# A change to a kernel

A Trainium2 kernel in Tile. Each change is traced through the code before it is run; then its result is given, and at the end why.

## The inputs

From the reference program:

~~~python
D_MODEL = 2048
BATCH = 1
SEQ = 256
DEPTH = 2
MIX_WIDTH = D_MODEL
A_HEAD_DIM = 64
A_WIDTH = 3 * D_MODEL // 8
A_Q_HEADS = A_WIDTH // A_HEAD_DIM
A_KV_HEADS = A_Q_HEADS // 3
A_GROUP = A_Q_HEADS // A_KV_HEADS
A_KV_WIDTH = A_KV_HEADS * A_HEAD_DIM
WINDOW = 128
ATTN_BLOCK = 128
ROPE_THETA = 500000.0
ROT_DIM = A_HEAD_DIM // 4
B_WIDTH = D_MODEL // 4
B_CONV_WIDTH = 31
C_HEAD_DIM = 128
C_HEADS = (MIX_WIDTH - A_WIDTH - B_WIDTH) // C_HEAD_DIM
C_WIDTH = C_HEADS * C_HEAD_DIM
C_CONV_WIDTH = 4
CHUNK = 64
EPS = 1e-6
MAX_POS_OFFSET = 4096
COL_SPLITS = (A_WIDTH, A_KV_WIDTH, A_KV_WIDTH, A_WIDTH,
              2 * B_WIDTH, B_WIDTH,
              3 * C_WIDTH, C_HEADS, C_HEADS, C_WIDTH)
IN_COLS = sum(COL_SPLITS)
kernel_name = "hybrid_swa_conformer_gdn_parallel"
_drawn_inputs = setup_inputs
def setup_inputs(seed: int = 0) -> dict:
    key = jax.random.key(seed)
    ks = jax.random.split(key, 24)
    nrm = jax.random.normal
    x = nrm(ks[0], (BATCH, SEQ, D_MODEL), jnp.float32)
    offset = jax.random.randint(ks[1], (BATCH, 1), 0, MAX_POS_OFFSET, dtype=jnp.int32)
    positions = (offset + jnp.arange(SEQ, dtype=jnp.int32)[None, :]).astype(jnp.int32)
    norm_w = 1.0 + 0.02 * nrm(ks[2], (DEPTH, D_MODEL))
    w_in = nrm(ks[3], (DEPTH, D_MODEL, IN_COLS)) * D_MODEL ** -0.5
    q_norm_w = 1.0 + 0.02 * nrm(ks[4], (DEPTH, A_HEAD_DIM))
    k_norm_w = 1.0 + 0.02 * nrm(ks[5], (DEPTH, A_HEAD_DIM))
    sinks = nrm(ks[6], (DEPTH, A_Q_HEADS))
    b_conv_w = nrm(ks[7], (DEPTH, B_CONV_WIDTH, B_WIDTH)) * B_CONV_WIDTH ** -0.5
    b_conv_b = 0.02 * nrm(ks[8], (DEPTH, B_WIDTH))
    b_ln_w = 1.0 + 0.02 * nrm(ks[9], (DEPTH, B_WIDTH))
    b_ln_b = 0.02 * nrm(ks[10], (DEPTH, B_WIDTH))
    b_pw_w = nrm(ks[11], (DEPTH, B_WIDTH, B_WIDTH)) * B_WIDTH ** -0.5
    b_pw_b = 0.02 * nrm(ks[12], (DEPTH, B_WIDTH))
    c_conv_w = nrm(ks[13], (DEPTH, C_CONV_WIDTH, 3 * C_WIDTH)) * C_CONV_WIDTH ** -0.5
    c_a_log = jnp.log(jax.random.uniform(ks[14], (DEPTH, C_HEADS), minval=1.0, maxval=16.0))
    dt = jnp.exp(jax.random.uniform(ks[15], (DEPTH, C_HEADS),
                                    minval=math.log(1e-3), maxval=math.log(1e-1)))
    c_dt_bias = dt + jnp.log(-jnp.expm1(-dt))
    c_onorm_w = 1.0 + 0.02 * nrm(ks[16], (DEPTH, C_HEAD_DIM))
    w_out = nrm(ks[17], (DEPTH, MIX_WIDTH, D_MODEL)) * MIX_WIDTH ** -0.5
    return {"x": x, "positions": positions, "norm_w": norm_w, "w_in": w_in,
            "q_norm_w": q_norm_w, "k_norm_w": k_norm_w, "sinks": sinks,
            "b_conv_w": b_conv_w, "b_conv_b": b_conv_b, "b_ln_w": b_ln_w,
            "b_ln_b": b_ln_b, "b_pw_w": b_pw_w, "b_pw_b": b_pw_b,
            "c_conv_w": c_conv_w, "c_a_log": c_a_log, "c_dt_bias": c_dt_bias,
            "c_onorm_w": c_onorm_w, "w_out": w_out}
def setup_inputs(seed=0):
    import zlib
    import numpy as np
    out = dict(_drawn_inputs(seed))
    spreads = {}
    factors = {'norm_w': 3.141,
     'q_norm_w': 8.0,
     'k_norm_w': 8.0,
     'sinks': 15.795,
     'b_conv_b': 5.644,
     'b_ln_w': 8.0,
     'b_ln_b': 8.0,
     'b_pw_b': 7.192,
     'c_onorm_w': 5.515}
    for name, (base, spread) in spreads.items():
        noise = np.random.default_rng([zlib.crc32(name.encode()), seed]).standard_normal(out[name].shape)
        drawn = base * np.exp(spread * noise) if base else spread * noise
        out[name] = __import__('jax').numpy.asarray(drawn.astype(out[name].dtype))
    for name, factor in factors.items():
        out[name] = (out[name] * factor).astype(out[name].dtype)
    return out
~~~

## The kernel

This version passes the check below. Parts that the changes do not touch are left out, as marked.

~~~python
import math
from contextlib import ExitStack
import concourse.bass as bass
import concourse.tile as tile
from concourse import mybir
from concourse._compat import with_exitstack
F32 = mybir.dt.float32
F32R = mybir.dt.float32r
I32 = mybir.dt.int32
AF = mybir.ActivationFunctionType
ALU = mybir.AluOpType
AX = mybir.AxisListType
PSUM = bass.MemoryType.PSUM
DRAM = bass.MemoryType.DRAM
P = 128
T = 256
D = 2048
KT = D // P
DEPTH = 2
EPS = 1e-6
HA, HKV, DA = 12, 4, 64
HC, DC = 6, 128
BT = 4
KB = 31
KC = 4
QA0, KA0, VA0, ZA0 = 0, 768, 1024, 1280
UB0, ZB0 = 2048, 3072
QC0, KC0, VC0 = 3584, 4352, 5120
BA0, ZC0 = 5888, 5900
NEG = -1.0e30
MAGIC = 12582912.0
TWO_PI = 2.0 * math.pi
# ... lines 33 to 35 left out
PI_LOW = 3.1415925
INV_FREQ = [500000.0 ** (-(2.0 * j) / 16.0) for j in range(8)]
class Background:
    def __init__(self):
        self.chain, self.fill = [], []
    def pump(self, budget):
        for tasks in (self.chain, self.fill):
            while budget > 0 and tasks:
                try:
                    budget -= next(tasks[0])
                except StopIteration:
                    tasks.pop(0)
    def run_chain(self):
        while self.chain:
            for _ in self.chain.pop(0):
                pass
    def drain(self):
        self.pump(1e30)
@with_exitstack
def hybrid_trunk(ctx: ExitStack, tc: tile.TileContext, x, positions, norm_w, w_in, q_norm_w,
# ... lines 56 to 58 left out
    V, S, G, PE = nc.vector, nc.scalar, nc.gpsimd, nc.tensor
    const = ctx.enter_context(tc.tile_pool(name="const", bufs=1))
    wp = ctx.enter_context(tc.tile_pool(name="wp", bufs=4))
    xp = ctx.enter_context(tc.tile_pool(name="xp", bufs=1))
    mp = ctx.enter_context(tc.tile_pool(name="mp", bufs=1))
    cp = ctx.enter_context(tc.tile_pool(name="cp", bufs=2))
    dp = ctx.enter_context(tc.tile_pool(name="dp", bufs=1, space=DRAM))
    pacc = ctx.enter_context(tc.tile_pool(name="pacc", bufs=3, space=PSUM))
    pmx = ctx.enter_context(tc.tile_pool(name="pmx", bufs=5, space=PSUM))
    uid = [0]
    def nm(s):
        uid[0] += 1
        return f"{s}_{uid[0]}"
    def big(shape, s, dt=F32):
        return mp.tile(shape, dt, tag="big", bufs=NBIG, name=nm(s))
    def mid(shape, s, dt=F32):
        return mp.tile(shape, dt, tag="mid", bufs=NMID, name=nm(s))
    def prj(shape, s, dt=F32):
        return mp.tile(shape, dt, tag=s, bufs=2, name=nm(s))
    def sml(shape, s, dt=F32):
        return mp.tile(shape, dt, tag="sml", bufs=NSML, name=nm(s))
    def cmp_(shape, s, dt=F32):
        return cp.tile(shape, dt, tag=s, bufs=2, name=nm(s))
    def bank(shape, s):
        return pmx.tile(shape, F32, tag="mx", name=nm(s))
    NBIG, NMID, NSML, WB = 10, 4, 9, 3
    def show(name, ap):
        if dbg is not None and name in dbg:
            nc.sync.dma_start(dbg[name], ap)
    ident = const.tile([P, P], F32, name="ident")
    G.memset(ident, 0.0)
    G.affine_select(out=ident, in_=ident, pattern=[[-1, P]], compare_op=ALU.not_equal, fill=1.0,
                    base=0, channel_multiplier=1)
    ones = const.tile([P, P], F32, name="ones")
    G.memset(ones, 1.0)
    onesr = const.tile([P, P], F32R, name="onesr")
    V.tensor_copy(onesr, ones)
    ucum = const.tile([P, P], F32, name="ucum")
    G.affine_select(out=ucum, in_=ones, pattern=[[1, P]], compare_op=ALU.is_ge, fill=0.0, base=0,
                    channel_multiplier=-1)
    lstr = const.tile([P, P], F32R, name="lstr")
    tmpc = const.tile([P, P], F32, name="tmpc")
    G.affine_select(out=tmpc, in_=ones, pattern=[[-1, P]], compare_op=ALU.is_gt, fill=0.0, base=0,
                    channel_multiplier=1)
    V.tensor_copy(lstr, tmpc)
    mask16 = const.tile([P, 4, 2, 16], F32, name="mask16")
    G.memset(mask16, 0.0)
    G.memset(mask16[:, :, 1, :], 1.0)
    G.affine_select(out=mask16, in_=mask16, pattern=[[-32, 4], [0, 2], [0, 16]],
                    compare_op=ALU.is_ge, fill=0.0, base=0, channel_multiplier=1)
    G.affine_select(out=mask16, in_=mask16, pattern=[[32, 4], [0, 2], [0, 16]],
                    compare_op=ALU.is_ge, fill=0.0, base=15, channel_multiplier=-1)
    amask = const.tile([P, 2, P], F32, name="amask")
    G.memset(amask, 0.0)
    G.affine_select(out=amask[:, 0, :], in_=amask[:, 0, :], pattern=[[1, P]],
                    compare_op=ALU.is_gt, fill=NEG, base=0, channel_multiplier=-1)
    G.affine_select(out=amask[:, 1, :], in_=amask[:, 1, :], pattern=[[-1, P]],
                    compare_op=ALU.is_ge, fill=NEG, base=0, channel_multiplier=1)
    mean_b = const.tile([P, P], F32, name="mean_b")
    G.memset(mean_b, 1.0 / 512.0)
    expo = const.tile([P, 2, 64], F32, name="expo")
    G.memset(expo[:, 0, :], -0.5)
    G.memset(expo[:, 1, :], 0.5)
    def power(dst, src, half, n):
        e = expo[:, half, :n]
        if len(src.shape) == 3:
            e = e.rearrange("p (a b) -> p a b", a=src.shape[1])
        G.tensor_tensor(dst, src, e, ALU.pow)
    prow = const.tile([66, P], F32, name="prow")
    for r0, a, r in ((0, norm_w, 32), (32, b_conv_b, 8), (40, b_ln_w, 8), (48, b_ln_b, 8),
                     (56, b_pw_b, 8), (64, c_onorm_w, 2)):
        S.dma_start(prow[r0:r0 + r, :], a.rearrange("l (k p) -> (l k) p", p=P))
    brow = mid([DEPTH * KB, 512], "brow")
    S.dma_start(brow, b_conv_w.rearrange("l k c -> (l k) c"))
    crow = [big([DEPTH * KC, 9 * P], "crow") for _ in range(2)]
    for i in range(2):
        S.dma_start(crow[i], c_conv_w.rearrange("l k c -> (l k) c")[:, 9 * P * i:9 * P * (i + 1)])
    qkw = const.tile([P, 2, DEPTH, DA], F32, name="qkw")
    S.dma_start(qkw[:, 0], q_norm_w.partition_broadcast(P))
    S.dma_start(qkw[:, 1], k_norm_w.partition_broadcast(P))
    snk = const.tile([P, DEPTH, HA], F32, name="snk")
    S.dma_start(snk, sinks.partition_broadcast(P))
    alog = const.tile([P, DEPTH, HC], F32, name="alog")
    S.dma_start(alog, c_a_log.partition_broadcast(P))
    dtb = const.tile([P, DEPTH, HC], F32, name="dtb")
    S.dma_start(dtb, c_dt_bias.partition_broadcast(P))
    posi = const.tile([P, 2], I32, name="posi")
    S.dma_start(posi, positions.rearrange("o (t p) -> p (o t)", p=P), allow_slow_non_contiguous=True)
    prm = const.tile([P, 66], F32, name="prm")
    cbt = const.tile([P, BT, DEPTH * KB], F32, name="cbt")
    cct = const.tile([P, 18, DEPTH * KC], F32, name="cct")
# ... lines 150 to 164 left out
    cs = const.tile([P, 2, 2, 8], F32, name="cs")
# ... lines 166 to 174 left out
        for which, shift in ((0, math.pi / 2), (1, 0.0)):
# ... lines 176 to 187 left out
    def stage(parts, n):
        st = wp.tile([P, 8 * 268], F32, tag="st", bufs=3, name=nm("st"))
        v = st[:, :8 * n].rearrange("p (k c) -> p k c", k=8)
        for c0, src in parts:
            nc.sync.dma_start(v[:, :, c0:c0 + src.shape[2]], src)
        return v
    def split(v):
        k, n = v.shape[1], v.shape[2]
        hi = wp.tile([P, 4 * 268], F32R, tag="wh", bufs=WB, name=nm("wh"))
        lo = wp.tile([P, 4 * 268], F32R, tag="wl", bufs=WB, name=nm("wl"))
        hi = hi[:, :k * n].rearrange("p (k c) -> p k c", k=k)
        lo = lo[:, :k * n].rearrange("p (k c) -> p k c", k=k)
        S.activation(hi, v, AF.Copy)
        V.tensor_tensor(lo, v, hi.bitcast(F32), ALU.subtract)
        return hi, lo
    bg = Background()
    BUD = {"ub": 1.2, "va": 1.3, "c": 0.5, "a": 1.2, "g": 1.2, "out": 1.3}
    ACT_TAPS = 3
    IMM = True
    def mm3(acc, wh, wl, ah, al, first, last):
        PE.matmul(acc, wh, ah, start=first, stop=False, skip_group_check=True)
        PE.matmul(acc, wh, al, start=False, stop=False, skip_group_check=True)
        PE.matmul(acc, wl, ah, start=False, stop=last, skip_group_check=True)
    def granules(parts_of):
        for s in range(2):
            v, = [stage(*parts_of(s))]
            for g in range(2):
                yield 8 * s + 4 * g, split(v[:, 4 * g:4 * g + 4, :])
    def channel_block(src, col, act, kind):
        acc = pacc.tile([P, 2, T], F32, tag="acc", name=nm("acc"))
        w = src.rearrange("(k p) c -> p k c", p=P)
        for k0, (hi, lo) in granules(
                lambda s: ([(0, w[:, 8 * s:8 * s + 8, col:col + 256])], 256)):
# ... lines 221 to 228 left out
    def token_block(src, cols, act, kind):
        n = sum(b for _, b in cols)
        accs = [pacc.tile([P, 512], F32, tag="acc", name=nm("acc")) for _ in range(2)]
        w = src.rearrange("(k p) c -> p k c", p=P)
        if n <= 268:
            def parts(s):
                r, c0 = [], 0
                for a, b in cols:
                    r.append((c0, w[:, 8 * s:8 * s + 8, a:a + b]))
                    c0 += b
                return r, n
            gr = granules(parts)
            step = 4
        else:
            col = cols[0][0]
            def gen():
                for s in range(4):
                    st = wp.tile([P, 8 * 268], F32, tag="st", bufs=3, name=nm("st"))
                    v = st[:, :2048].rearrange("p (k c) -> p k c", k=4)
                    nc.sync.dma_start(v, w[:, 4 * s:4 * s + 4, col:col + 512])
                    for g in range(2):
                        yield 4 * s + 2 * g, split(v[:, 2 * g:2 * g + 2, :])
            gr = gen()
            step = 2
        for k0, (hi, lo) in gr:
            for k in range(step):
                ah, al = act(k0 + k)
                for tb in range(2):
                    ts = slice(tb * P, (tb + 1) * P)
                    acc = accs[tb][:, :n]
                    f, e = k0 + k == 0, k0 + k == KT - 1
                    PE.matmul(acc, ah[:, ts], hi[:, k, :], start=f, stop=False)
                    PE.matmul(acc, ah[:, ts], lo[:, k, :], start=False, stop=False)
                    PE.matmul(acc, al[:, ts], hi[:, k, :], start=False, stop=e)
            bg.pump(BUD[kind])
        return accs
    xscr = dp.tile([KT // 2, P, 2 * T], F32, name="xscr")
    xh, xl, ssq = {}, {}, {}
    def set_x(l, i, xt):
        nc.sync.dma_start(xscr[i], xt.rearrange("p a t -> p (a t)"))
        for c in range(2):
            k = 2 * i + c
            nw = prm[:, l * KT + k:l * KT + k + 1]
            h = xp.tile([P, T], F32R, tag=f"xh{k}", name=nm("xh"))
            lo = xp.tile([P, T], F32R, tag=f"xl{k}", name=nm("xl"))
# ... lines 274 to 276 left out
        sq = mid([P, 2, T], "sq")
        S.activation(sq, xt, AF.Square)
        if i == 0:
            acc = cp.tile([P, 2, T], F32, tag="ssq", bufs=1, name=nm("ssq"))
# ... lines 281 to 284 left out
    def row_of(col, f, name):
        dg = mid([P, 2, P], "dg")
        for tb in range(2):
            V.tensor_scalar(dg[:, tb, :], ident, col[:, tb:tb + 1], f, ALU.mult, ALU.mult)
        ps = bank([P, T], "rowp")
        PE.matmul(ps, ones, dg.rearrange("p a t -> p (a t)"), start=True, stop=True)
        r = cp.tile([P, T], F32, tag=name, bufs=1, name=nm(name)) if name == "hrow" else \
            mid([P, T], name)
        V.tensor_copy(r, ps)
        return r
    def norm_scale(l):
        ps = bank([P, 2], "ssp")
        for tb in range(2):
            for c in range(2):
                PE.matmul(ps[:, tb:tb + 1], ssq[l][:, c, tb * P:(tb + 1) * P], ones[:, 0:1],
                          start=(c == 0), stop=(c == 1))
        m = cmp_([P, 2], "msq")
        V.tensor_scalar(m, ps, 1.0 / D, EPS, ALU.mult, ALU.add)
        rstd = cmp_([P, 2], "rstd")
        power(rstd, m, 0, 2)
        return rstd, row_of(rstd, 0.5, "hrow")
    def bc2(row):
        return row.unsqueeze(1).to_broadcast([P, 2, T])
    def half_silu(dst, hx):
        th = prj([P, 2, T], "th")
        S.activation(th, hx, AF.Tanh)
        V.scalar_tensor_tensor(dst, th, 1.0, hx, ALU.add, ALU.mult)
    def layer(l):
        win, wout = w_in[l], w_out[l]
        act = lambda k: (xh[k], xl[k])
        scale = {}
        def get_scale():
            if not scale:
                scale["rstd"], scale["hrow"] = norm_scale(l)
            return scale["rstd"], scale["hrow"]
        def proj(col, kind, z=None):
            acc = channel_block(win, col, act, kind)
            _, hrow = get_scale()
            if z is None:
                z = prj([P, 2, T], "z")
            V.tensor_tensor(z, acc, bc2(hrow), ALU.mult)
            return z
        res = {}
        bh = big([P, BT, T], "bh")
        for i in range(2):
            proj(UB0 + 256 * i, "ub", bh[:, 2 * i:2 * i + 2, :])
        for i in range(2):
            g = proj(UB0 + 512 + 256 * i, "ub")
            th = prj([P, 2, T], "th")
            S.activation(th, g, AF.Tanh)
            bi = bh[:, 2 * i:2 * i + 2, :]
            V.scalar_tensor_tensor(bi, th, 1.0, bi, ALU.add, ALU.mult)
        show(f"bh{l}", bh)
        bg.fill.append(mixer_b(l, bh, res))
        accs = token_block(win, [(VA0, 256), (BA0, 12)], act, "va")
        rstd, hrow = get_scale()
        va = mp.tile([P, 2, HKV, DA], F32, tag="va", bufs=1, name=nm("va"))
        ba = cmp_([P, 2, 2 * HC], "ba")
        for tb in range(2):
            S.activation(va[:, tb].rearrange("p h d -> p (h d)"), accs[tb][:, :256], AF.Copy,
                         scale=rstd[:, tb:tb + 1])
            S.activation(ba[:, tb, :], accs[tb][:, 256:268], AF.Copy, scale=rstd[:, tb:tb + 1])
        beta2, g = c_scalars(l, ba)
        show(f"g{l}", g)
        kT = big([P, HC, T], "ckT")
        ssk = cmp_([P, 2, HC], "ssk")
        ssqq = cmp_([P, 2, HC], "ssqq")
        def conv(ct, z, dst):
            ca = prj([P, 2, T], "ca")
            for c in range(2):
                w = cct[:, ct + c, l * KC:(l + 1) * KC]
                S.activation(ca[:, c, :], z[:, c, :], AF.Copy, scale=w[:, 3:4])
                for s in range(1, 4):
                    V.scalar_tensor_tensor(ca[:, c, s:], z[:, c, :T - s], w[:, 3 - s:4 - s],
                                           ca[:, c, s:], ALU.mult, ALU.add)
            half_silu(dst, ca)
        def sums(src, dst, h0):
            ps = bank([P, 2, 2, DC], "tsum")
            for c in range(2):
                for tb in range(2):
                    PE.transpose(ps[:, c, tb, :], src[:, h0 + c, tb * P:(tb + 1) * P], ident)
            for c in range(2):
                for tb in range(2):
                    junk = cmp_([P, DC], "junk")
                    S.activation(junk, ps[:, c, tb, :], AF.Square,
                                 accum_out=dst[:, tb, h0 + c:h0 + c + 1])
        qs = big([P, 2, HA, DA], "aqs")
        ks = mid([P, 2, HKV, DA], "aks")
        ssa = cmp_([P, 2, HA + HKV], "ssa")
        def qk_block(blk):
            accs = token_block(win, [(512 * blk, 512)], act, "a")
            for tb in range(2):
                r = rstd[:, tb:tb + 1]
                if blk == 0:
                    S.activation(qs[:, tb, 0:8, :].rearrange("p h d -> p (h d)"), accs[tb],
                                 AF.Copy, scale=r)
                else:
                    S.activation(qs[:, tb, 8:12, :].rearrange("p h d -> p (h d)"),
                                 accs[tb][:, :256], AF.Copy, scale=r)
                    S.activation(ks[:, tb].rearrange("p h d -> p (h d)"), accs[tb][:, 256:],
                                 AF.Copy, scale=r)
                sq = mid([P, 8, DA], "asq")
                S.activation(sq.rearrange("p h d -> p (h d)"), accs[tb], AF.Square, scale=r)
                V.tensor_reduce(ssa[:, tb, 8 * blk:8 * blk + 8], sq, AX.X, ALU.add)
        for i in range(3):
            z = proj(KC0 + 256 * i, "c")
            conv(6 + 2 * i, z, kT[:, 2 * i:2 * i + 2, :])
            sums(kT, ssk, 2 * i)
        sk = cmp_([P, 2, HC], "sk")
        V.tensor_scalar(sk, ssk, EPS, None, ALU.add)
        nk = cmp_([P, 2, HC], "nk")
        power(nk, sk, 1, 2 * HC)
        tj = cmp_([P, 2, HC], "tj")
        V.reciprocal(tj, sk)
        V.scalar_tensor_tensor(tj, tj, 0.5, beta2, ALU.mult, ALU.mult)
        qk_block(0)
        qT = big([P, HC, T], "cqT")
        for i in range(3):
            z = proj(QC0 + 256 * i, "c")
            conv(2 * i, z, qT[:, 2 * i:2 * i + 2, :])
            sums(qT, ssqq, 2 * i)
        qk_block(1)
        bg.chain.append(mixer_a(l, qs, ks, va, ssa, res))
        if IMM: bg.run_chain()
        vr = big([P, 2, HC, DC], "cvr")
        for i in range(3):
            z = proj(VC0 + 256 * i, "c")
            vt = mid([P, 2, T], "vt")
            conv(12 + 2 * i, z, vt)
            ps = bank([P, 2, 2, DC], "vtp")
            for c in range(2):
                for tb in range(2):
                    PE.transpose(ps[:, c, tb, :], vt[:, c, tb * P:(tb + 1) * P], ident)
            V.tensor_tensor(
                vr[:, :, 2 * i:2 * i + 2, :].rearrange("p t h d -> p h t d"), ps,
                nk[:, :, 2 * i:2 * i + 2].rearrange("p t h -> p h t").unsqueeze(3)
                .to_broadcast([P, 2, 2, DC]), ALU.mult)
        show(f"kT{l}", kT)
        show(f"qT{l}", qT)
        show(f"vr{l}", vr)
        bg.chain.append(mixer_c(l, qT, kT, vr, tj, g, ssqq, res))
        if IMM: bg.run_chain()
        y = {}
        for key, n, col, k0 in (("a", 6, ZA0, 0), ("b", 4, ZB0, 6), ("c", 6, ZC0, 10)):
            s = big([P, n, T], "s" + key)
            for i in range(n // 2):
                z = proj(col + 256 * i, "g")
                half_silu(s[:, 2 * i:2 * i + 2, :], z)
            bg.fill.append(gated(key, n, k0, s, res, y))
        bg.drain()
        for i in range(KT // 2):
            xt = xp.tile([P, 2, T], F32, tag="xt", bufs=3, name=nm("xt"))
            nc.scalar.dma_start(xt.rearrange("p a t -> p (a t)"), xscr[i])
            acc = channel_block(wout, 256 * i, lambda k: y[k], "out")
            V.tensor_tensor(xt, xt, acc, ALU.add)
            if l + 1 < DEPTH:
                set_x(l + 1, i, xt)
            else:
                ps = bank([P, 2, 2, P], "otp")
                for tb in range(2):
                    for c in range(2):
                        PE.transpose(ps[:, tb, c, :], xt[:, c, tb * P:(tb + 1) * P], ident)
                ot = mid([P, 2, 256], "ot")
                S.activation(ot, ps.rearrange("p t c q -> p t (c q)"), AF.Copy)
                nc.sync.dma_start(
                    out[0].rearrange("(t p) c -> p t c", p=P)[:, :, 256 * i:256 * i + 256], ot)
    def gated(key, n, k0, s, res, y):
        while key not in res:
            bg.chain and bg.pump(0.1)
        o = res.pop(key)
        yh = big([P, n, T], "yh", F32R)
        yl = big([P, n, T], "yl", F32R)
        for i in range(n // 2):
            cc = slice(2 * i, 2 * i + 2)
            V.tensor_tensor(s[:, cc, :], s[:, cc, :], o[:, cc, :], ALU.mult)
            S.activation(yh[:, cc, :], s[:, cc, :], AF.Copy)
            V.tensor_tensor(yl[:, cc, :], s[:, cc, :], yh[:, cc, :].bitcast(F32), ALU.subtract)
            for c in range(2):
                y[k0 + 2 * i + c] = (yh[:, 2 * i + c, :], yl[:, 2 * i + c, :])
            yield 1.2
    def mixer_b(l, h, res):
        acc = big([P, BT, T], "bacc")
        for k in range(KB - 1, -1, -1):
            s = KB - 1 - k
            on_act = s % ACT_TAPS == 1
            if on_act:
                pr = big([P, BT, T], "bpr")
            for i in range(BT):
                w = cbt[:, i, l * KB + k:l * KB + k + 1]
                if s == 0:
                    S.activation(acc[:, i, :], h[:, i, :], AF.Identity, scale=w,
                                 bias=prm[:, 32 + l * BT + i:33 + l * BT + i])
                elif on_act:
                    S.activation(pr[:, i, s:], h[:, i, :T - s], AF.Copy, scale=w)
                else:
                    V.scalar_tensor_tensor(acc[:, i, s:], h[:, i, :T - s], w, acc[:, i, s:],
                                           ALU.mult, ALU.add)
                    yield 0.38
            if on_act:
                V.tensor_tensor(acc[:, :, s:], acc[:, :, s:], pr[:, :, s:], ALU.add)
                yield 1.1
        show(f"bconv{l}", acc)
        s2 = mid([P, 2, T], "s2")
        V.tensor_tensor(s2, acc[:, 0:2, :], acc[:, 2:4, :], ALU.add)
        mu = bank([P, T], "mu")
        for c in range(2):
            PE.matmul(mu, mean_b, s2[:, c, :], start=(c == 0), stop=(c == 1))
        V.tensor_tensor(acc, acc, mu.unsqueeze(1).to_broadcast([P, BT, T]), ALU.subtract)
        yield 1.8
        sq = big([P, BT, T], "bsq")
        S.activation(sq, acc, AF.Square)
        V.tensor_tensor(sq[:, 0:2, :], sq[:, 0:2, :], sq[:, 2:4, :], ALU.add)
        ps = bank([P, 2], "bss")
        for tb in range(2):
            for c in range(2):
                PE.matmul(ps[:, tb:tb + 1], sq[:, c, tb * P:(tb + 1) * P], mean_b[:, 0:1],
                          start=(c == 0), stop=(c == 1))
        m = cmp_([P, 2], "bvar")
        V.tensor_scalar(m, ps, EPS, None, ALU.add)
        r = cmp_([P, 2], "brs")
        power(r, m, 0, 2)
        row = row_of(r, 1.0, "brow")
        yield 1.5
        V.tensor_tensor(acc, acc, row.unsqueeze(1).to_broadcast([P, BT, T]), ALU.mult)
        yield 1.1
        sh = big([P, BT, T], "bsh", F32R)
        sl = big([P, BT, T], "bsl", F32R)
        for i in range(BT):
            c = l * BT + i
            S.activation(acc[:, i, :], acc[:, i, :], AF.Identity, bias=prm[:, 48 + c:49 + c],
                         scale=prm[:, 40 + c:41 + c])
        for i in range(2):
            cc = slice(2 * i, 2 * i + 2)
            half_silu(acc[:, cc, :], acc[:, cc, :])
            S.activation(sh[:, cc, :], acc[:, cc, :], AF.Copy)
            V.tensor_tensor(sl[:, cc, :], acc[:, cc, :], sh[:, cc, :].bitcast(F32), ALU.subtract)
            yield 1.5
        w = b_pw_w[l].rearrange("(k p) c -> p k c", p=P)
        o = big([P, BT, T], "ob")
        for half in range(2):
            st = wp.tile([P, 8 * 268], F32, tag="st", bufs=3, name=nm("st"))
            v = st[:, :1024].rearrange("p (k c) -> p k c", k=4)
            nc.sync.dma_start(v, w[:, :, 256 * half:256 * half + 256])
            wh, wl = split(v)
            ps = bank([P, 2, T], "pwp")
            for c in range(2):
                for k in range(4):
                    cc = slice(c * P, (c + 1) * P)
                    mm3(ps[:, c, :], wh[:, k, cc], wl[:, k, cc], sh[:, k, :], sl[:, k, :],
                        c == 0 and k == 0, k == 3)
            for c in range(2):
                i = 2 * half + c
                S.activation(o[:, i, :], ps[:, c, :], AF.Identity,
                             bias=prm[:, 56 + l * BT + i:57 + l * BT + i])
            yield 1.5
        show(f"ob{l}", o)
        res["b"] = o
    def c_scalars(l, ba):
        beta2 = cmp_([P, 2, HC], "beta2")
        S.activation(beta2, ba[:, :, 0:HC], AF.Tanh, scale=0.5)
        V.tensor_scalar(beta2, beta2, 1.0, None, ALU.add)
        xa = cmp_([P, 2, HC], "xa")
        V.tensor_tensor(xa, ba[:, :, HC:], dtb[:, l].unsqueeze(1).to_broadcast([P, 2, HC]),
                        ALU.add)
        na = cmp_([P, 2, HC], "na")
# ... lines 550 to 556 left out
        e = cmp_([P, 2, HC], "ea")
        V.tensor_scalar(e, yv, 1.0, None, ALU.subtract)
        V.tensor_tensor(e, u, e, ALU.subtract)
        ry = cmp_([P, 2, HC], "rya")
        V.reciprocal(ry, yv)
# ... lines 562 to 564 left out
        g = cmp_([P, 2, HC], "ga")
        V.scalar_tensor_tensor(g, ln, -1.0, alog[:, l].unsqueeze(1).to_broadcast([P, 2, HC]),
                               ALU.mult, ALU.mult)
        return beta2, g
    def mixer_c(l, qT, kT, vr, tj, g, ssq_, res):
        gh = cmp_([P, 2, HC], "gh", F32R)
        V.tensor_copy(gh, g)
        gl = cmp_([P, 2, HC], "gl", F32R)
        V.tensor_tensor(gl, g, gh.bitcast(F32), ALU.subtract)
        e0 = big([P, HC, T], "e0")
        e1 = big([P, HC, P], "e1")
        tail = cmp_([P, HC], "tail")
        tp = bank([P, HC], "tailp")
        PE.matmul(tp, lstr, gh[:, 0, :], start=True, stop=False)
        PE.matmul(tp, lstr, gl[:, 0, :], start=False, stop=True)
        V.tensor_copy(tail, tp)
        for tb in range(2):
            gu = big([P, 2, HC, P], "gu", F32R)
            for i, gg in enumerate((gh, gl)):
                G.tensor_tensor(gu[:, i], gg[:, tb].bitcast(F32).unsqueeze(2).to_broadcast([P, HC, P]),
                                ucum.unsqueeze(1).to_broadcast([P, HC, P]), ALU.mult)
            for hh in range(2):
                hs = slice(3 * hh, 3 * hh + 3)
                ps = bank([P, 3, P], "dec")
                for i in range(2):
                    PE.matmul(ps.rearrange("p h t -> p (h t)"), lstr,
                              gu[:, i, hs, :].rearrange("p h t -> p (h t)"), start=(i == 0),
                              stop=(i == 1))
                S.activation(e0[:, hs, 0:P] if tb == 0 else e1[:, hs, :], ps, AF.Exp)
                if tb == 1:
                    ps = bank([P, 3, P], "dec")
# ... lines 596 to 599 left out
                    for h in range(3):
                        S.activation(e0[:, 3 * hh + h, P:], ps[:, h, :], AF.Exp,
                                     bias=tail[:, 3 * hh + h:3 * hh + h + 1])
                yield 0.2
        for tb, e in ((0, e0[:, :, 0:P]), (1, e1)):
            G.affine_select(out=e, in_=e, pattern=[[0, HC], [1, P]], compare_op=ALU.is_ge,
                            fill=0.0, base=0, channel_multiplier=-1)
        G.tensor_tensor(e0, e0, tj[:, 0, :].unsqueeze(2).to_broadcast([P, HC, T]), ALU.mult)
        G.tensor_tensor(e1, e1, tj[:, 1, :].unsqueeze(2).to_broadcast([P, HC, P]), ALU.mult)
        show(f"e0{l}", e0)
        yield 0.2
        kk0 = big([P, HC, T], "kk0")
        kq0 = big([P, HC, T], "kq0")
        k1 = big([P, HC, 2, P], "k1")
        for h in range(HC):
            ps = bank([P, 2, T], "gram")
            PE.matmul(ps[:, 0, :], kT[:, h, 0:P], kT[:, h, :], start=True, stop=True)
            PE.matmul(ps[:, 1, :], kT[:, h, 0:P], qT[:, h, :], start=True, stop=True)
            V.tensor_tensor(kk0[:, h, :], ps[:, 0, :], e0[:, h, :], ALU.mult)
            V.tensor_tensor(kq0[:, h, :], ps[:, 1, :], e0[:, h, :], ALU.mult)
            yield 0.7
        for h0 in range(0, HC, 2):
            ps = bank([P, 2, 2, P], "gram")
            for h in range(2):
                PE.matmul(ps[:, h, 0, :], kT[:, h0 + h, P:], kT[:, h0 + h, P:], start=True, stop=True)
                PE.matmul(ps[:, h, 1, :], kT[:, h0 + h, P:], qT[:, h0 + h, P:], start=True, stop=True)
            V.tensor_tensor(k1[:, h0:h0 + 2], ps,
                            e1[:, h0:h0 + 2, :].unsqueeze(2).to_broadcast([P, 2, 2, P]), ALU.mult)
            yield 0.7
        show(f"kk0{l}", kk0)
        yd = (kk0[:, :, 0:P], k1[:, :, 0, :])
        scr = dp.tile([8, 2, HC, 16, 16], F32, tag="scr", bufs=1, name=nm("scr"))
        for b in range(8):
            for tb in range(2):
                bs = slice(16 * b, 16 * b + 16)
                nc.sync.dma_start(scr[b, tb].rearrange("h j i -> j h i"), yd[tb][bs, :, bs])
        yb = sml([96, 16, 16], "yb")
# ... lines 637 to 641 left out
        G.memset(m16, 0.0)
        bt = big([P, 2 * HC, P], "bt")
        mk = mask16.rearrange("p a b c -> p (a b c)").unsqueeze(1).to_broadcast([P, HC, P])
        for tb in range(2):
            G.tensor_tensor(bt[:, tb * HC:(tb + 1) * HC, :], yd[tb], mk, ALU.mult)
        mb = sml([96, 16, 16], "mb")
        V.memset(mb, 0.0)
        V.memset(mb.rearrange("p j i -> p (j i)")[:, 0:256:17], 1.0)
        yield 0.3
        tmp = sml([96, 256], "tmp")
        for i in range(1, 16):
            t = tmp[:, :i * i].rearrange("p (c j) -> p c j", c=i)
            V.tensor_tensor(t, mb[:, :i, :i].rearrange("p j c -> p c j"),
                            yb[:, :i, i].unsqueeze(1).to_broadcast([96, i, i]), ALU.mult)
            V.tensor_reduce(mb[:, i, :i], t, AX.X, ALU.add, negate=True)
            yield 0.3
        mbt = sml([96, 16, 16], "mbt")
        V.tensor_copy(mbt, mb.rearrange("p j c -> p c j"))
        scr2 = dp.tile([2, 8, 2 * HC, 16, 16], F32, tag="scr2", bufs=1, name=nm("scr2"))
# ... lines 661 to 684 left out
        def yt(u, rows, cols):
            return yd[u // HC][rows, u % HC, cols]
# ... lines 687 to 732 left out
        for tb in range(2):
# ... lines 734 to 774 left out
        for h0 in range(0, HC, 2):
            ps = bank([P, 2, T], "cot")
            for h in range(2):
                for tb in range(2):
                    PE.transpose(ps[:, h, tb * P:(tb + 1) * P], os_[:, tb, h0 + h, :], ident)
            S.activation(o[:, h0:h0 + 2, :], ps, AF.Copy, scale=prm[:, 64 + l:65 + l])
            yield 0.2
        show(f"oc{l}", o)
        res["c"] = o
    def mixer_a(l, qs, ks, va, ssa, res):
        H = HA + HKV
        rr = cmp_([P, 2, H], "arr")
        V.tensor_scalar(rr, ssa, 1.0 / DA, EPS, ALU.mult, ALU.add)
        power(rr, rr, 0, 2 * H)
        for tb in range(2):
            V.tensor_tensor(qs[:, tb], qs[:, tb],
                            rr[:, tb, :HA].unsqueeze(2).to_broadcast([P, HA, DA]), ALU.mult)
            V.tensor_tensor(ks[:, tb], ks[:, tb],
                            rr[:, tb, HA:].unsqueeze(2).to_broadcast([P, HKV, DA]), ALU.mult)
            G.tensor_tensor(qs[:, tb], qs[:, tb],
                            qkw[:, 0, l].unsqueeze(1).to_broadcast([P, HA, DA]), ALU.mult)
            G.tensor_tensor(ks[:, tb], ks[:, tb],
                            qkw[:, 1, l].unsqueeze(1).to_broadcast([P, HKV, DA]), ALU.mult)
            yield 1.2
        for a, n in ((qs, HA), (ks, HKV)):
            x1, x2 = a[:, :, :, 0:8], a[:, :, :, 8:16]
            cb = cs[:, 0].unsqueeze(2).to_broadcast([P, 2, n, 8])
            sb = cs[:, 1].unsqueeze(2).to_broadcast([P, 2, n, 8])
            t = mid([P, 2, n, 8], "rt1")
            t2 = mid([P, 2, n, 8], "rt2")
            G.tensor_tensor(t, x2, sb, ALU.mult)
            G.tensor_tensor(t2, x1, sb, ALU.mult)
            G.tensor_tensor(x1, x1, cb, ALU.mult)
            G.tensor_tensor(x2, x2, cb, ALU.mult)
            G.tensor_tensor(x1, x1, t, ALU.subtract)
            G.tensor_tensor(x2, x2, t2, ALU.add)
        kd = big([P, 2, HKV, 2, DA], "kd")
        for tb in range(2):
            S.activation(kd[:, tb], ks[:, tb].unsqueeze(2).to_broadcast([P, HKV, 2, DA]), AF.Copy)
        show(f"qs{l}", qs)
        qT = big([P, HA // 2, T], "aqT")
        kT = big([P, HKV, T], "akT")
        for src, dst, n in ((qs, qT, HA // 2), (kd, kT, HKV)):
            v = src.rearrange("p t a d -> p t (a d)") if src is qs else \
                src.rearrange("p t h a d -> p t (h a d)")
            for i0 in range(0, n, 2):
                ps = bank([P, 2, T], "qkt")
                for i in range(2):
                    for tb in range(2):
                        PE.transpose(ps[:, i, tb * P:(tb + 1) * P],
                                     v[:, tb, (i0 + i) * P:(i0 + i + 1) * P], ident)
                S.activation(dst[:, i0:i0 + 2, :], ps, AF.Copy)
                yield 0.2
        mx = cmp_([P, HA, 2], "amx")
        nm_ = cmp_([P, HA, 2], "anm")
        den = cmp_([P, HA, 2], "aden")
        ex = cmp_([P, HA, 2], "aex")
        am = amask.rearrange("p a b -> p (a b)")
        o = big([P, HA // 2, T], "oa")
        for pr in range(HA // 2):
            s2 = []
            for r in range(2):
                h = 2 * pr + r
                kv = h // 3
                rs = slice(64 * r, 64 * r + 64)
                ps = bank([P, 384], "sc")
                PE.matmul(ps[:, 0:P], qT[rs, pr, 0:P], kT[rs, kv, 0:P], start=True, stop=True)
                PE.matmul(ps[:, P:], qT[rs, pr, P:], kT[rs, kv, :], start=True, stop=True)
                s = sml([P, 384], "sm")
                sk = snk[:, l, h:h + 1]
                V.tensor_tensor_reduce(s[:, 0:P], ps[:, 0:P], amask[:, 1, :], 1.0, sk, ALU.add,
                                       ALU.max, mx[:, h, 0:1])
                V.tensor_tensor_reduce(s[:, P:], ps[:, P:], am, 1.0, sk, ALU.add, ALU.max,
                                       mx[:, h, 1:2])
                s2.append(s)
                yield 0.8
            hs = slice(2 * pr, 2 * pr + 2)
            V.tensor_scalar(nm_[:, hs, :], mx[:, hs, :], -1.0, None, ALU.mult)
            V.tensor_tensor(ex[:, hs, :], nm_[:, hs, :],
                            snk[:, l, hs].unsqueeze(2).to_broadcast([P, 2, 2]), ALU.add)
            S.activation(ex[:, hs, :], ex[:, hs, :], AF.Exp)
            for r in range(2):
                h = 2 * pr + r
                for b, seg in ((0, slice(0, P)), (1, slice(P, 384))):
                    S.activation(s2[r][:, seg], s2[r][:, seg], AF.Exp, bias=nm_[:, h, b:b + 1],
# ... lines 860 to 899 left out
_INS = ['x', 'positions', 'norm_w', 'w_in', 'q_norm_w', 'k_norm_w', 'sinks', 'b_conv_w', 'b_conv_b',
        'b_ln_w', 'b_ln_b', 'b_pw_w', 'b_pw_b', 'c_conv_w', 'c_a_log', 'c_dt_bias', 'c_onorm_w',
        'w_out']
_OUTS = [((1, T, D), 'float32')]
def kernel(**inputs):
# ... lines 905 to 911 left out
    for name in _INS:
        a = _np.ascontiguousarray(inputs[name])
        arrays[f"in_{name}_dram"] = a
        args.append(nc.dram_tensor(f"in_{name}_dram", a.shape, _mybir.dt.from_np(a.dtype), kind="ExternalInput").ap())
    for i, (shape, dtype) in enumerate(_OUTS):
        dt = _mybir.dt.from_np(_np.dtype(dtype))
        args.append(nc.dram_tensor(f"out_{i}_dram", shape, dt, kind="ExternalOutput").ap())
# ... lines 919 to 921 left out
    got = tuple(r.results[0][f"out_{i}_dram"] for i in range(len(_OUTS)))
    return got[0]
~~~

## The check

Each version is built for the chip and then run in the instruction-level simulator with its race detector on. The run must end, and the outputs must be finite and agree with the reference within bounds. A version can fail by a data race, a semaphore race, a deadlock, NaN or inf, wrong values, a read of memory that it has not written, or a refusal by the build. The simulator fills memory that was never written with NaN and refuses most reads of bytes that still belong to an earlier tile. Tile gives a tile its slot at its first write; tiles of one tag take their slots in the order in which the code first writes them, while other ready work may be reordered; a deadlock over slots is found when the kernel is built.

## Change 1, to the kernel above

~~~diff
--- before.py
+++ after.py
@@ -73,6 +73,8 @@
         return mp.tile(shape, dt, tag="big", bufs=NBIG, name=nm(s))
     def mid(shape, s, dt=F32):
         return mp.tile(shape, dt, tag="mid", bufs=NMID, name=nm(s))
+    def bt_(shape, s, dt=F32):
+        return mp.tile(shape, dt, tag="bt", bufs=NB, name=nm(s))
     def prj(shape, s, dt=F32):
         return mp.tile(shape, dt, tag=s, bufs=2, name=nm(s))
     def sml(shape, s, dt=F32):
@@ -81,7 +83,7 @@
         return cp.tile(shape, dt, tag=s, bufs=2, name=nm(s))
     def bank(shape, s):
         return pmx.tile(shape, F32, tag="mx", name=nm(s))
-    NBIG, NMID, NSML, WB = 10, 4, 9, 3
+    NBIG, NB, NMID, NSML, WB = 9, 4, 3, 8, 3
     def show(name, ap):
         if dbg is not None and name in dbg:
             nc.sync.dma_start(dbg[name], ap)
@@ -97,7 +99,7 @@
     G.affine_select(out=ucum, in_=ones, pattern=[[1, P]], compare_op=ALU.is_ge, fill=0.0, base=0,
                     channel_multiplier=-1)
     lstr = const.tile([P, P], F32R, name="lstr")
-    tmpc = const.tile([P, P], F32, name="tmpc")
+    tmpc = prj([P, P], "ca")
     G.affine_select(out=tmpc, in_=ones, pattern=[[-1, P]], compare_op=ALU.is_gt, fill=0.0, base=0,
                     channel_multiplier=1)
     V.tensor_copy(lstr, tmpc)
@@ -325,7 +327,7 @@
             V.tensor_tensor(z, acc, bc2(hrow), ALU.mult)
             return z
         res = {}
-        bh = big([P, BT, T], "bh")
+        bh = bt_([P, BT, T], "bh")
         for i in range(2):
             proj(UB0 + 256 * i, "ub", bh[:, 2 * i:2 * i + 2, :])
         for i in range(2):
@@ -368,9 +370,6 @@
                     junk = cmp_([P, DC], "junk")
                     S.activation(junk, ps[:, c, tb, :], AF.Square,
                                  accum_out=dst[:, tb, h0 + c:h0 + c + 1])
-        qs = big([P, 2, HA, DA], "aqs")
-        ks = mid([P, 2, HKV, DA], "aks")
-        ssa = cmp_([P, 2, HA + HKV], "ssa")
         def qk_block(blk):
             accs = token_block(win, [(512 * blk, 512)], act, "a")
             for tb in range(2):
@@ -397,15 +396,11 @@
         tj = cmp_([P, 2, HC], "tj")
         V.reciprocal(tj, sk)
         V.scalar_tensor_tensor(tj, tj, 0.5, beta2, ALU.mult, ALU.mult)
-        qk_block(0)
         qT = big([P, HC, T], "cqT")
         for i in range(3):
             z = proj(QC0 + 256 * i, "c")
             conv(2 * i, z, qT[:, 2 * i:2 * i + 2, :])
             sums(qT, ssqq, 2 * i)
-        qk_block(1)
-        bg.chain.append(mixer_a(l, qs, ks, va, ssa, res))
-        if IMM: bg.run_chain()
         vr = big([P, 2, HC, DC], "cvr")
         for i in range(3):
             z = proj(VC0 + 256 * i, "c")
@@ -422,16 +417,31 @@
         show(f"kT{l}", kT)
         show(f"qT{l}", qT)
         show(f"vr{l}", vr)
-        bg.chain.append(mixer_c(l, qT, kT, vr, tj, g, ssqq, res))
-        if IMM: bg.run_chain()
+        for _ in mixer_c(l, qT, kT, vr, tj, g, ssqq, res):
+            pass
+        qs = big([P, 2, HA, DA], "aqs")
+        ks = mid([P, 2, HKV, DA], "aks")
+        ssa = cmp_([P, 2, HA + HKV], "ssa")
+        for blk in range(2):
+            qk_block(blk)
+        for _ in mixer_a(l, qs, ks, va, ssa, res):
+            pass
         y = {}
-        for key, n, col, k0 in (("a", 6, ZA0, 0), ("b", 4, ZB0, 6), ("c", 6, ZC0, 10)):
-            s = big([P, n, T], "s" + key)
+        for key, n, col, k0 in (("c", 6, ZC0, 10), ("a", 6, ZA0, 0), ("b", 4, ZB0, 6)):
+            new = bt_ if key == "b" else big
+            if key == "b":
+                bg.drain()
+            yh = new([P, n, T], "yh" + key, F32R)
+            yl = new([P, n, T], "yl" + key, F32R)
             for i in range(n // 2):
                 z = proj(col + 256 * i, "g")
-                half_silu(s[:, 2 * i:2 * i + 2, :], z)
-            bg.fill.append(gated(key, n, k0, s, res, y))
-        bg.drain()
+                half_silu(z, z)
+                cc = slice(2 * i, 2 * i + 2)
+                V.tensor_tensor(z, z, res[key][:, cc, :], ALU.mult)
+                S.activation(yh[:, cc, :], z, AF.Copy)
+                V.tensor_tensor(yl[:, cc, :], z, yh[:, cc, :].bitcast(F32), ALU.subtract)
+                for c in range(2):
+                    y[k0 + 2 * i + c] = (yh[:, 2 * i + c, :], yl[:, 2 * i + c, :])
         for i in range(KT // 2):
             xt = xp.tile([P, 2, T], F32, tag="xt", bufs=3, name=nm("xt"))
             nc.scalar.dma_start(xt.rearrange("p a t -> p (a t)"), xscr[i])
@@ -448,27 +458,13 @@
                 S.activation(ot, ps.rearrange("p t c q -> p t (c q)"), AF.Copy)
                 nc.sync.dma_start(
                     out[0].rearrange("(t p) c -> p t c", p=P)[:, :, 256 * i:256 * i + 256], ot)
-    def gated(key, n, k0, s, res, y):
-        while key not in res:
-            bg.chain and bg.pump(0.1)
-        o = res.pop(key)
-        yh = big([P, n, T], "yh", F32R)
-        yl = big([P, n, T], "yl", F32R)
-        for i in range(n // 2):
-            cc = slice(2 * i, 2 * i + 2)
-            V.tensor_tensor(s[:, cc, :], s[:, cc, :], o[:, cc, :], ALU.mult)
-            S.activation(yh[:, cc, :], s[:, cc, :], AF.Copy)
-            V.tensor_tensor(yl[:, cc, :], s[:, cc, :], yh[:, cc, :].bitcast(F32), ALU.subtract)
-            for c in range(2):
-                y[k0 + 2 * i + c] = (yh[:, 2 * i + c, :], yl[:, 2 * i + c, :])
-            yield 1.2
     def mixer_b(l, h, res):
-        acc = big([P, BT, T], "bacc")
+        acc = bt_([P, BT, T], "bacc")
         for k in range(KB - 1, -1, -1):
             s = KB - 1 - k
             on_act = s % ACT_TAPS == 1
             if on_act:
-                pr = big([P, BT, T], "bpr")
+                pr = bt_([P, BT, T], "bpr")
             for i in range(BT):
                 w = cbt[:, i, l * KB + k:l * KB + k + 1]
                 if s == 0:
@@ -491,7 +487,7 @@
             PE.matmul(mu, mean_b, s2[:, c, :], start=(c == 0), stop=(c == 1))
         V.tensor_tensor(acc, acc, mu.unsqueeze(1).to_broadcast([P, BT, T]), ALU.subtract)
         yield 1.8
-        sq = big([P, BT, T], "bsq")
+        sq = bt_([P, BT, T], "bsq")
         S.activation(sq, acc, AF.Square)
         V.tensor_tensor(sq[:, 0:2, :], sq[:, 0:2, :], sq[:, 2:4, :], ALU.add)
         ps = bank([P, 2], "bss")
@@ -507,8 +503,8 @@
         yield 1.5
         V.tensor_tensor(acc, acc, row.unsqueeze(1).to_broadcast([P, BT, T]), ALU.mult)
         yield 1.1
-        sh = big([P, BT, T], "bsh", F32R)
-        sl = big([P, BT, T], "bsl", F32R)
+        sh = bt_([P, BT, T], "bsh", F32R)
+        sl = bt_([P, BT, T], "bsl", F32R)
         for i in range(BT):
             c = l * BT + i
             S.activation(acc[:, i, :], acc[:, i, :], AF.Identity, bias=prm[:, 48 + c:49 + c],
@@ -520,7 +516,7 @@
             V.tensor_tensor(sl[:, cc, :], acc[:, cc, :], sh[:, cc, :].bitcast(F32), ALU.subtract)
             yield 1.5
         w = b_pw_w[l].rearrange("(k p) c -> p k c", p=P)
-        o = big([P, BT, T], "ob")
+        o = bt_([P, BT, T], "ob")
         for half in range(2):
             st = wp.tile([P, 8 * 268], F32, tag="st", bufs=3, name=nm("st"))
             v = st[:, :1024].rearrange("p (k c) -> p k c", k=4)
@@ -572,7 +568,8 @@
         gl = cmp_([P, 2, HC], "gl", F32R)
         V.tensor_tensor(gl, g, gh.bitcast(F32), ALU.subtract)
         e0 = big([P, HC, T], "e0")
-        e1 = big([P, HC, P], "e1")
+        k1 = big([P, HC, 2, P], "k1")
+        e1 = k1[:, :, 0, :]
         tail = cmp_([P, HC], "tail")
         tp = bank([P, HC], "tailp")
         PE.matmul(tp, lstr, gh[:, 0, :], start=True, stop=False)
@@ -608,23 +605,22 @@
         G.tensor_tensor(e1, e1, tj[:, 1, :].unsqueeze(2).to_broadcast([P, HC, P]), ALU.mult)
         show(f"e0{l}", e0)
         yield 0.2
-        kk0 = big([P, HC, T], "kk0")
+        kk0 = e0
         kq0 = big([P, HC, T], "kq0")
-        k1 = big([P, HC, 2, P], "k1")
         for h in range(HC):
             ps = bank([P, 2, T], "gram")
             PE.matmul(ps[:, 0, :], kT[:, h, 0:P], kT[:, h, :], start=True, stop=True)
             PE.matmul(ps[:, 1, :], kT[:, h, 0:P], qT[:, h, :], start=True, stop=True)
+            V.tensor_tensor(kq0[:, h, :], ps[:, 1, :], e0[:, h, :], ALU.mult)
             V.tensor_tensor(kk0[:, h, :], ps[:, 0, :], e0[:, h, :], ALU.mult)
-            V.tensor_tensor(kq0[:, h, :], ps[:, 1, :], e0[:, h, :], ALU.mult)
             yield 0.7
         for h0 in range(0, HC, 2):
             ps = bank([P, 2, 2, P], "gram")
             for h in range(2):
                 PE.matmul(ps[:, h, 0, :], kT[:, h0 + h, P:], kT[:, h0 + h, P:], start=True, stop=True)
                 PE.matmul(ps[:, h, 1, :], kT[:, h0 + h, P:], qT[:, h0 + h, P:], start=True, stop=True)
-            V.tensor_tensor(k1[:, h0:h0 + 2], ps,
-                            e1[:, h0:h0 + 2, :].unsqueeze(2).to_broadcast([P, 2, 2, P]), ALU.mult)
+            for w in (1, 0):
+                V.tensor_tensor(k1[:, h0:h0 + 2, w, :], ps[:, :, w, :], e1[:, h0:h0 + 2, :], ALU.mult)
             yield 0.7
         show(f"kk0{l}", kk0)
         yd = (kk0[:, :, 0:P], k1[:, :, 0, :])
@@ -808,21 +804,19 @@
             G.tensor_tensor(x2, x2, cb, ALU.mult)
             G.tensor_tensor(x1, x1, t, ALU.subtract)
             G.tensor_tensor(x2, x2, t2, ALU.add)
-        kd = big([P, 2, HKV, 2, DA], "kd")
-        for tb in range(2):
-            S.activation(kd[:, tb], ks[:, tb].unsqueeze(2).to_broadcast([P, HKV, 2, DA]), AF.Copy)
         show(f"qs{l}", qs)
         qT = big([P, HA // 2, T], "aqT")
         kT = big([P, HKV, T], "akT")
-        for src, dst, n in ((qs, qT, HA // 2), (kd, kT, HKV)):
-            v = src.rearrange("p t a d -> p t (a d)") if src is qs else \
-                src.rearrange("p t h a d -> p t (h a d)")
+        for src, dst, n in ((qs, qT, HA // 2), (ks, kT, HKV)):
             for i0 in range(0, n, 2):
                 ps = bank([P, 2, T], "qkt")
                 for i in range(2):
                     for tb in range(2):
-                        PE.transpose(ps[:, i, tb * P:(tb + 1) * P],
-                                     v[:, tb, (i0 + i) * P:(i0 + i + 1) * P], ident)
+                        if src is qs:
+                            v = qs[:, tb, 2 * (i0 + i):2 * (i0 + i) + 2, :]
+                        else:
+                            v = ks[:, tb, i0 + i, :].unsqueeze(1).to_broadcast([P, 2, DA])
+                        PE.transpose(ps[:, i, tb * P:(tb + 1) * P], v, ident)
                 S.activation(dst[:, i0:i0 + 2, :], ps, AF.Copy)
                 yield 0.2
         mx = cmp_([P, HA, 2], "amx")
~~~

### Trace

1. Hunks in diff order.
 - `bt_` is a new helper: tag "bt", `bufs=NB`.
 - Counts change: big 10 to 9, bt new at 4, mid 4 to 3, sml 9 to 8.
 - `tmpc` moves from const to `prj([P, P], "ca")`.
 - `bh` moves to bt.
 - `qs`, `ks`, `ssa` and both `qk_block` calls move behind mixer_c; mixer_c and mixer_a are run by plain loops.
 - `gated` is inlined in the order c, a, b, with `yh`/`yl` in big (bt for b) and `z` updated in place.
 - mixer_b: `acc`, `pr`, `sq`, `sh`, `sl`, `o` go to bt.
 - mixer_c: `e1` becomes `k1[:, :, 0, :]`, `kk0 = e0`, products are reordered.
 - mixer_a: `kd` is removed; transposes read `qs` and a broadcast of `ks`.

2. `tmpc`. The affine_select on G writes all [P, P] from `ones`, then `V.tensor_copy(lstr, tmpc)` reads it. The tag "ca" slot is [P, 2, T] = 2048 B from `conv`, so 512 B fit, and the slot is free after one read. `prj`, `mp`, `uid` are defined above the line.

3. Space, bytes per partition. big −6144, bt +4·4096 = +16384, mid −2048, sml −1536, `tmpc` −512: net +6144.
 New visible total:
 - mp: 55296 + 16384 + 6144 + 12288 + 12288 (z, th, ca) + 2048 (va) = 104448.
 - wp: 25728 + 12864 + 12864 = 51456.
 - xp: 32768 + 6144 = 38912.
 - const: about 8900.
 - cp: about 8200, with a few tags in unseen lines guessed.
 The sum is near 211900. The Trainium skill's SBUF page gives about 208 KiB = 212992 usable. About 1 KiB is left, and unseen tiles in rope_tables and mixer_c may add to it. The exact total cannot be formed from the printed lines; this stays an open risk.

4. bt with four slots: does mixer_b ever need five? In the taps `bh`, `acc` and one or two `pr` are live: `pr` is written at s = 1, 4, ..., 28, and each is consumed by `acc + pr` on V before the next is needed. After s = 30 `bh` is dead. `sq` lives with `acc`. Then `acc`, `sh`, `sl` are three, and `o` is the fourth. For key b, `bg.drain()` stands before `yh`: `o`, `yh`, `yl` are three. Layer 1's `bh` comes with `yhb`, `ylb` at most draining. No trip needs a fifth.

5. big with nine slots. During mixer_c: `kT`, `qT`, `vr`, `e0`, two `gu`, `k1` make seven; then `kq0` and `bt` while the `gu` are released: seven again. The omitted solver lines add more. Before the change the same stretch also carried `oa` and mixer_b's tiles inside ten, plus separate `e1` and `kk0` earlier. Two or more tenants are gone against one lost slot. Afterwards `oc`, `qs`, `aqT`, `akT`, `oa` are five, and `oc`, `oa` with four y tiles are six. This holds.

6. mid with three slots is the tight one. In the rotary part of mixer_a `ks`, `rt1`, `rt2` are all live: exactly three. Could mixer_b be suspended at that moment holding `row`, whose reader is after `yield 1.5`? mixer_a runs with no pump, so that reader would be traced only after `rt2`. The budget must be counted.
 Taps form ten periods: one yield of 1.1, then eight of 0.38. The four "va" pumps (1.3) reach the middle of period 1. The pump in channel_block is left out; taking one per granule as in token_block, nine "c" blocks give 36 pumps of 0.5. Two finish period 1, thirty cover periods 2 to 7 at five pumps each, and four leave two taps of period 8.
 `qk_block(0)` has eight pumps of 1.2: pump 3 ends the taps, pump 4 does the 1.8 step, pump 5 makes `row`, pump 6 consumes it, pump 8 does the first pointwise half. `qk_block(1)` finishes mixer_b in its first two pumps. So `row` is gone before `ks` is first written, and `ks` plus one `asq` per tb is two. Under that count mixer_a meets an empty mixer_b in both layers, since `bg.drain()` empties fill each time.

7. sml at eight: visible tenants in mixer_c are `yb`, `mb`, `tmp`, `mbt`; in mixer_a two `sm` per pair. The others sit in omitted lines, so no count can be closed there; nothing printed reaches eight.

8. `e1` inside `k1`. Who writes slot 0 first? `S.activation(... else e1[:, hs, :], ps, AF.Exp)` for hh = 0, 1 covers all six heads, then G masks and scales in place. In the Gram loop, w = 1 writes `k1[..., 1, :]` from `e1`, then w = 0 writes `k1[..., 0, :]` over the very elements it reads, head pair by head pair. The reverse order would have spoiled w = 1; the given `(1, 0)` does not. Each call has one PSUM input and one SBUF input, legal for VectorE by the Trainium skill's PSUM page.

9. `kk0 = e0`: for each h, `kq0` reads `e0[:, h]` first, then `kk0` overwrites it with the same start and pattern. Heads are disjoint. The later `yd` reads `kk0[:, :, 0:P]` and `k1[:, :, 0, :]`, both now products. Tile's access history orders V after G. Whether an omitted line reads the old `e0` cannot be seen.

10. Moved attention. `rstd`, `va` and `accs` keep their writers; `rstd` has one tile per layer in a two-slot tag. mixer_a receives `ssa` filled for heads 0–7 and 8–15 by blk 0 and 1. `res["c"]` and `res["a"]` exist before the gate loop, and `res["b"]` after the drain.

11. Gate loop. `half_silu(z, z)`: `th` is read from `z`, then V writes `z` element for element. Multiply, copy to `yh`, and the residual `yl` follow on the same values as in `gated`. `y` gets indices 10–15, 0–5, 6–9: all sixteen are present before `lambda k: y[k]`. No pump falls between `z` and its last use, so two slots suffice.

12. Transposes. For q: `qs[:, tb, 2j:2j+2, :]` is 128 contiguous columns, the same as the former flat slice. For k: the `[P, 2, DA]` view with step 0 gives the same 64 columns twice, which is what `kd[h, 0..1]` held, so rows 0–63 and 64–127 of `kT` hold one head, and `qT[rs]`, `kT[rs]` agree. By the Trainium skill's SBUF page an operand is a start and step/count pairs, so a later dim of step 0 is encodable; the skill does not say how the builder treats a three-dim transpose input. No printed line refuses it.

13. Forecast. No unordered access, unwritten read or changed value was found. The remaining risks are the space margin of about 1 KiB, unseen sml and mid tenants, and the multi-dim transpose operand. The riskiest new access is the in-place `k1` over `e1`, closed by `for w in (1, 0)`. A pass is the likelier end; a refusal over space or operand comes next, then a slot deadlock.

Verdict before the run: it passes the check (chance of passing: 69 in 100).

### Result

The version was refused by the build.

~~~text
AssertionError: matmul: the stationary operand (lhsT) lowers to [[512, 128], [0, 2], [1, 64]], which must be a [K, M] pattern with exactly one free dimension (got 3 dims including the partition dim); slice or rearrange lhsT so its free dims merge (the compiler back end: "RHS AP can only have one free dimension")
  line 914, in kernel: hybrid_trunk(tc, *args)
  line 893, in hybrid_trunk: layer(l)
  line 427, in layer: for _ in mixer_a(l, qs, ks, va, ssa, res):
  line 819, in mixer_a: PE.transpose(ps[:, i, tb * P:(tb + 1) * P], v, ident)
~~~

## Trying a fix

Step 12 judged this view encodable and left the builder's treatment open. The pattern [[512, 128], [0, 2], [1, 64]] is `ks`: 2·4·64 = 512 columns per row, then the step-0 dim that `to_broadcast([P, 2, DA])` adds. `PE.transpose` takes its data as lhsT, whose free dims must merge into one; a step of 0 cannot merge with 64 unit steps. The q view has row 1536, and its steps 64 and 1 merge; those transposes are traced first and passed. The removal of `kd` set the fault off. A repair can supply the 64 columns physically twice, as 128 contiguous ones. A tile per head pair is 2·2·2·64·4 = 2048 bytes, exactly a "ca" slot, idle once the convolutions are done, so neither a big slot nor new space is taken. No other printed transpose reads a broadcast.

~~~diff
--- before.py
+++ after.py
@@ -810,4 +810,9 @@
         for src, dst, n in ((qs, qT, HA // 2), (ks, kT, HKV)):
             for i0 in range(0, n, 2):
+                if src is not qs:
+                    kd = prj([P, 2, 2, 2, DA], "ca")
+                    for tb in range(2):
+                        S.activation(kd[:, tb], ks[:, tb, i0:i0 + 2, :].unsqueeze(2)
+                                     .to_broadcast([P, 2, 2, DA]), AF.Copy)
                 ps = bank([P, 2, T], "qkt")
                 for i in range(2):
@@ -816,5 +821,5 @@
                             v = qs[:, tb, 2 * (i0 + i):2 * (i0 + i) + 2, :]
                         else:
-                            v = ks[:, tb, i0 + i, :].unsqueeze(1).to_broadcast([P, 2, DA])
+                            v = kd[:, tb, i].rearrange("p a d -> p (a d)")
                         PE.transpose(ps[:, i, tb * P:(tb + 1) * P], v, ident)
                 S.activation(dst[:, i0:i0 + 2, :], ps, AF.Copy)
~~~

Each k transpose now reads 128 contiguous columns holding one head twice, so lhsT has one free dim and `kT` keeps its values. The two pair tiles fit the two "ca" slots; every earlier `ca` has been read by then, and the next layer's waits only for transposes. No pool grows. The first fault may have hidden the narrow space total or a slot deadlock among the left-out sml and mid tenants, which keeps the chance below certainty. Chance of passing: 77 in 100.

The patched version passed the check.

The run confirms that the duplicated key columns pass the build and that the printed risks over space and slots did not come true; nothing was run on a chip. The patch cures the fault. It gives up part of the change: the two ScalarE copies of each layer return as four of half the size, though in "ca" slots rather than a big one, and the key transposes must wait for them. No other printed place needs mending.

## Why change 1 failed

The deciding rule is the builder's, and it comes from the message: the stationary operand of a matmul, which for `PE.transpose` is the data, must lower to a partition dim and exactly one free dim. A view that other instructions can take as an input is not thereby allowed there.

Before the change `kd` protected these lines: `S.activation` read the broadcast of `ks` and wrote each head twice, so the flattened slice that `PE.transpose` read was one run of 128 columns.

On a chip. The build refuses this version, so no program exists and nothing reaches a chip.

The trace in hindsight. Step 12 went wrong. It found the right view, "the `[P, 2, DA]` view with step 0", then closed on "No printed line refuses it", that is, on the absence of a rule. It assumed that a pattern which instructions in general can encode is accepted as a matmul's stationary operand.

The SBUF page cited says that an operand has step/count pairs; that bounds operands in general and does not license this one. The printed code hinted at the rule: `kd` was filled by a copy only to duplicate each head, and the old loop flattened its sources with `rearrange` before transposing. Whether the two free dims merge was arithmetic: the outer step would have to be 1·64 = 64, and it is 0.

Step 13 did list the multi-dim operand as a risk but forecast a pass. Step 5 counts the printed tiles correctly, yet its claim "This holds" also depended on omitted lines; the patched version, which leaves the big tiles as they were, passed and so bears that claim out.

To carry over. When a change gives a matmul's stationary operand, or the data of a PE transpose, a new view, write out its lowered [step, count] list and check that its free dims merge into one; a broadcast dim of step 0 and count above 1 before a run of unit steps does not.
